# A change to a kernel

A Trainium2 kernel in raw Bass. Each change is traced through the code before it is run; then its result is given, and at the end why.

## The inputs

From the reference program:

~~~python
D_MODEL = 1024
BATCH = 1
SEQ = 256
DEPTH = 2
N_HEADS = 8
QK_NOPE_DIM = 64
QK_ROPE_DIM = 32
V_HEAD_DIM = 64
Q_LORA_RANK = 384
KV_LORA_RANK = 256
ROPE_THETA = 10000.0
Q_BLOCK = 128
CONV_CHANNELS = 512
CONV_WIDTH = 31
POOL_WINDOWS = (2, 4, 8, 16)
POOL_GROUPS = 4
POOL_CHANNELS = 512
POOL_GROUP_DIM = POOL_CHANNELS // POOL_GROUPS
N_BRANCHES = 3
D_FF = -(-8 * D_MODEL // (3 * 256)) * 256
EPS = 1e-6
IN_WIDTHS = (Q_LORA_RANK, KV_LORA_RANK, QK_ROPE_DIM, 2 * CONV_CHANNELS, POOL_CHANNELS, N_BRANCHES * D_MODEL)
D_IN = sum(IN_WIDTHS)
kernel_name = "hybrid_mla_conformer_pool_gated_block"
_drawn_inputs = setup_inputs
def setup_inputs(seed: int = 0) -> dict:
    key = jax.random.key(seed)
    ks = jax.random.split(key, 32)
    L, D = DEPTH, D_MODEL
    def dense(k, shape, fan_in):
        return jax.random.normal(k, shape, jnp.float32) * fan_in ** -0.5
    def gain(k, shape):
        return 1.0 + 0.02 * jax.random.normal(k, shape, jnp.float32)
    x = jax.random.normal(ks[0], (BATCH, SEQ, D), jnp.float32)
    offsets = jax.random.randint(ks[1], (BATCH, 1), 0, 4096, dtype=jnp.int32)
    positions = offsets + jnp.arange(SEQ, dtype=jnp.int32)[None, :]
    return {
        "x": x,
        "positions": positions,
        "mix_norm_pre": gain(ks[2], (L, D)),
        "w_in": dense(ks[3], (L, D, D_IN), D),
        "q_norm": gain(ks[4], (L, Q_LORA_RANK)),
        "w_uq": dense(ks[5], (L, Q_LORA_RANK, N_HEADS * (QK_NOPE_DIM + QK_ROPE_DIM)), Q_LORA_RANK),
        "kv_norm": gain(ks[6], (L, KV_LORA_RANK)),
        "w_uk": dense(ks[7], (L, KV_LORA_RANK, N_HEADS * QK_NOPE_DIM), KV_LORA_RANK),
        "w_uv": dense(ks[8], (L, KV_LORA_RANK, N_HEADS * V_HEAD_DIM), KV_LORA_RANK),
        "w_attn_o": dense(ks[9], (L, N_HEADS * V_HEAD_DIM, D), N_HEADS * V_HEAD_DIM),
        "conv_w": dense(ks[10], (L, CONV_WIDTH, CONV_CHANNELS), CONV_WIDTH),
        "conv_b": 0.02 * jax.random.normal(ks[11], (L, CONV_CHANNELS), jnp.float32),
        "conv_ln_g": gain(ks[12], (L, CONV_CHANNELS)),
        "conv_ln_b": 0.02 * jax.random.normal(ks[13], (L, CONV_CHANNELS), jnp.float32),
        "w_conv_o": dense(ks[14], (L, CONV_CHANNELS, D), CONV_CHANNELS),
        "pool_w": dense(ks[15], (L, POOL_GROUPS, POOL_GROUP_DIM, POOL_GROUP_DIM), POOL_GROUP_DIM),
        "pool_scale": 1.0 + 0.1 * jax.random.normal(ks[16], (L, POOL_CHANNELS), jnp.float32),
        "w_pool_o": dense(ks[17], (L, POOL_CHANNELS, D), POOL_CHANNELS),
        "w_mix_o": dense(ks[18], (L, D, D), D),
        "mix_norm_post": gain(ks[19], (L, D)),
        "ffn_norm_pre": gain(ks[20], (L, D)),
        "w_gate": dense(ks[21], (L, D, D_FF), D),
        "w_up": dense(ks[22], (L, D, D_FF), D),
        "w_down": dense(ks[23], (L, D_FF, D), D_FF),
        "ffn_norm_post": gain(ks[24], (L, D)),
    }
def setup_inputs(seed=0):
    import zlib
    import numpy as np
    out = dict(_drawn_inputs(seed))
    spreads = {}
    factors = {'q_norm': 8.0,
     'kv_norm': 8.0,
     'conv_ln_g': 12.088,
     'conv_ln_b': 21.094,
     'ffn_norm_post': 3.576,
     'pool_scale': 3.719}
    for name, (base, spread) in spreads.items():
        noise = np.random.default_rng([zlib.crc32(name.encode()), seed]).standard_normal(out[name].shape)
        drawn = base * np.exp(spread * noise) if base else spread * noise
        out[name] = __import__('jax').numpy.asarray(drawn.astype(out[name].dtype))
    for name, factor in factors.items():
        out[name] = (out[name] * factor).astype(out[name].dtype)
    return out
~~~

## The kernel

This version passes the check below. Parts that the changes do not touch are left out, as marked.

~~~python
from contextlib import ExitStack
import concourse.bass as bass
import numpy as np
from concourse import mybir
F32 = mybir.dt.float32
F32R = mybir.dt.float32r
I32 = mybir.dt.int32
ALU = mybir.AluOpType
ACT = mybir.ActivationFunctionType
AX_X = mybir.AxisListType.X
P = 128
LAYERS, SEQ, D = 2, 256, 1024
TOK = SEQ // P
KD = D // P
HEADS, NOPE, ROPE, VDIM = 8, 64, 32, 64
QK = NOPE + ROPE
HR = ROPE // 2
Q_RANK, KV_RANK = 384, 256
CONV, TAPS = 512, 31
# ... lines 20 to 22 left out
FT = D_FF // P
# ... lines 24 to 29 left out
WU = 1024
RING = 4
(U_G, U_A, U_CQ, U_CKV, U_Q, U_POOL, U_K, U_V, U_MT, U_GATE, U_POOLO, U_ATTNO, U_CONVO, U_MIX, U_FFN,
 U_LAST, U_DOWN, UNITS) = (0, 4, 8, 12, 16, 19, 23, 24, 25, 26, 50, 54, 58, 62, 70, 110, 114, 136)
# ... lines 34 to 55 left out
    before = PAIR[pair][:PAIR[pair].index(use)]
# ... lines 57 to 59 left out
    return len([u for u in upto if pair == 0 or u not in WIDE])
TP = (["X0", "X1", "X2", "X3", "HC0", "HC1", "CQ0", "CQ1", "CKV0", "CKV1", "Q0", "Q1", "Q2", "Q3", "MT0", "MT1",
       "K0", "K1", "K2", "K3", "P0", "P1", "P2", "P3", "O0", "P4", "P5", "P6", "P7", "O1",
# ... lines 63 to 69 stand in the diff
TP_FULL = (tp_fulls(T_USES - 2), tp_fulls(T_USES - 1))
M_Q, M_D, M_S, M_STAT = 0, 1, 2, 6
M_USES = 7
R_X, R_CQ, R_CKV, R_MIX, R_F, R_DOWN, NSTAT = 0, 2, 4, 6, 8, 10, 12
STAT_WIDTH = [D, D, Q_RANK, Q_RANK, KV_RANK, KV_RANK, D, D, D, D, D, D]
# ... lines 75 to 82 stand in the diff
def after_gate(i):
    half = i // 2
    if i % 2 == 0:
        return (half - 1 if 0 <= half - 1 < STEPS else None, half - 2 if 0 <= half - 2 < STEPS else None, None)
    return None, None, half - 2 if 0 <= half - 2 < STEPS else None
# ... lines 88 to 97 left out
def build(nc, W, par_d, const_d, gain_d, x_d, pos_d, out_d):
    with ExitStack() as ctx:
        def sb(name, shape, dt=F32):
            return ctx.enter_context(nc.sbuf_tensor(name, shape, dt))
        def sem(name):
            return ctx.enter_context(nc.semaphore(name))
        raw = sb("raw", [P, RING, WU])
        w_hi = sb("w_hi", [P, RING, WU], F32R)
        w_lo = sb("w_lo", [P, RING, WU], F32R)
# ... lines 107 to 109 left out
        hT_hi = sb("hT_hi", [P, FT, SEQ], F32R)
        hT_lo = sb("hT_lo", [P, FT, SEQ], F32R)
# ... lines 112 to 115 left out
        hc = sb("hc", [P, TOK, CONV])
        sg = sb("sg", [P, TOK, 512])
        u_sb = sb("u_sb", [P, TOK, 512])
# ... lines 119 to 122 left out
        gates = sb("gates", [P, TOK, 3 * D])
# ... lines 124 to 126 left out
        ident_r = sb("ident_r", [P, P], F32R)
        mask_r = sb("mask_r", [P, SEQ], F32R)
# ... lines 129 to 138 left out
        half = sb("half", [P, 1])
# ... lines 140 to 143 left out
        q_sb, k_sb = qk[:, 0], qk[:, 1]
        qk_flat = qk[:, :, :, :].rearrange("p a t n -> p (a t n)")
        probs = qk_flat[:, 0:1024].rearrange("p (b i n) -> p b i n", b=2, i=2)
# ... lines 147 to 152 stand in the diff
        hid = u_sb
        ident = const[:, K_ID:K_ID + P]
        ones = const[:, K_ONE:K_ONE + P]
        mask = const[:, K_MASK:K_MASK + P]
        acc = ctx.enter_context(nc.psum_tensor("acc", [P, 4, 512], F32))
        tp = ctx.enter_context(nc.psum_tensor("tp", [P, 2, 512], F32))
        misc = ctx.enter_context(nc.psum_tensor("misc", [P, 2, 512], F32))
        raw_in = [sem(f"raw_in{s}") for s in range(RING)]
        hi_done = sem("hi_done")
        lo_done = sem("lo_done")
        pool_lo = sem("pool_lo")
        unit_used = sem("unit_used")
        full = [sem(f"full{b}") for b in range(2)]
        free = [sem(f"free{b}") for b in range(4)]
        tp_full = [sem(f"tp_full{b}") for b in range(2)]
        tp_free = [sem(f"tp_free{b}") for b in range(2)]
        tp_hi = sem("tp_hi")
# ... lines 170 to 176 stand in the diff
        setup = sem("setup")
        ang_ready = sem("ang_ready")
        tables = sem("tables")
        half_set = sem("half_set")
        rhalf_done = sem("rhalf_done")
        mask_in = sem("mask_in")
# ... lines 183 to 214 left out
        def tokens(t):
            return slice(t * P, (t + 1) * P)
        def split3(ap, a):
            return ap.rearrange("p (a b) -> p a b", a=a)
        def f(ap):
            return ap.bitcast(F32)
        def lo_ready(eng, g):
            eng.wait_ge(pool_lo if on_pool(g) else lo_done, lo_count(g))
        def acc_full(eng, l, b, use):
# ... lines 224 to 228 left out
            else:
                eng.wait_ge(unit_used, l * UNITS + LAST_UNIT[pair][use] + 1)
        def acc_freed(eng, l, b, use):
            eng.wait_ge(free[b], l * FREED + freed(b // 2, use) + 1)
        def tp_filled(eng, l, n):
            if TP[n] == "MT1":
                eng.wait_ge(unit_used, l * UNITS + U_MT + 1)
            else:
                eng.wait_ge(tp_full[n % 2], l * TP_FULL[n % 2] + tp_fulls(n))
        def tp_emptied(eng, l, n):
            eng.wait_ge(tp_free[n % 2], l * (T_USES // 2) + n // 2 + 1)
        def hi_stored(eng, l, n):
            eng.wait_ge(tp_hi, l * len(HI_OF) + HI_OF.index(TP[n]) + 1)
        def misc_emptied(eng, l, b, use):
            eng.wait_ge(misc_free[b], l * M_USES + use + 1)
# ... lines 244 to 248 left out
        def _(sp):
            sp.dma_start(x[:, 0, :], x_d[0:P, :]).then_inc(x_in[0], 16)
            sp.dma_start(const[:, 0:K_ONE], const_d[:, 0:K_ONE]).then_inc(const_in, 16)
            sp.dma_start(par[:, :, :], par_d).then_inc(const_in, 16)
            sp.dma_start(pos_i[:, :], pos_d).then_inc(const_in, 16)
# ... lines 254 to 260 stand in the diff
                if l or n:
                    sp.wait_ge(yg_done, l * 8 + n * 4)
                sp.dma_start(gain[:, :], gain_d[l * 2 + n:l * 2 + n + 1, :].to_broadcast((P, D))
                             ).then_inc(gain_in, 16)
            for l in range(LAYERS):
                for u in range(UNITS):
                    load(l, u, unit_width(u))
# ... lines 268 to 271 left out
            for t in range(TOK):
                for h in range(2):
                    sp.wait_ge(x_ready[t], 4 * (LAYERS - 1) + 3 + h)
                    k = slice(512 * h, 512 * (h + 1))
                    sp.dma_start(out_d[t * P:(t + 1) * P, k], x[:, t, k]).then_inc(stored, 16)
            sp.wait_ge(stored, 16 * 2 * TOK)
        @block.tensor
        def _(pe):
            def mm3(out, a_hi, a_lo, b_hi, b_lo, start, stop):
                pe.matmul(out, a_hi, b_hi, start=start, stop=False)
                pe.matmul(out, a_hi, b_lo, start=False, stop=False)
                return pe.matmul(out, a_lo, b_hi, start=False, stop=stop)
            XT, HT = (xT_hi, xT_lo), (hT_hi, hT_lo)
            def tok_mm(g, t, kts, width, banks, srcT, first, last):
                s_hi, s_lo = srcT
                s = g % RING
                for i, kt in enumerate(kts):
                    for j, b in enumerate(banks):
                        c = (i * len(banks) + j) * width
                        mm = mm3(b, s_hi[:, kt, tokens(t)], s_lo[:, kt, tokens(t)],
# ... lines 292 to 294 left out
            for l in range(LAYERS):
# ... lines 296 to 306 left out
                def tp_wait(n):
                    if l * (T_USES // 2) + n // 2:
                        pe.wait_ge(tp_free[n % 2], l * (T_USES // 2) + n // 2)
                def misc_wait(b, use):
                    if l * M_USES + use:
                        pe.wait_ge(misc_free[b], l * M_USES + use)
                def col_group(u0, n, per, width, pair, use, srcT, kt0=0, beside=None, after=None, mid=None):
                    for i in range(n):
                        if beside:
                            beside(i)
                        unit_ready(u0 + i)
                        for t in range(TOK):
                            b = 2 * pair + t
                            if i == 0:
                                bank_free(b, use)
                            if t == 1 and i == n - 1 and mid:
                                mid()
                            kts = [kt0 + i * per + k for k in range(per)]
                            mm = tok_mm(base + u0 + i, t, kts, width, [acc[:, b, 0:width]], srcT,
                                        kt0, kt0 + n * per - 1)
                            if t == 1:
                                mm.then_inc(unit_used, 1)
                            elif i == n - 1:
                                mm.then_inc(full[pair], 1)
                        if after:
                            after(i)
                def transposes(n, blocks):
                    b = n % 2
                    tp_wait(n)
                    for i, (src, rows) in enumerate(blocks):
                        mm = pe.transpose(tp[0:rows, b, i * P:(i + 1) * P], src, ident)
                    mm.then_inc(tp_full[b], 1)
                def x_transposes(l, name, t):
                    for h in range(2):
# ... lines 341 to 346 left out
                        if n // 2:
                            pe.wait_ge(tp_free[b], n // 2)
                        for k in range(4):
                            mm = pe.transpose(tp[:, b, k * P:(k + 1) * P],
                                              x[:, t, (4 * h + k) * P:(4 * h + k + 1) * P], ident)
                        mm.then_inc(tp_full[b], 1)
                def first_group(u0, name, use):
                    for t in range(TOK):
# ... lines 355 to 357 left out
                        for i in range(4):
# ... lines 359 to 362 left out
                            mm = tok_mm(base + u0 + i, t, [2 * i, 2 * i + 1], 512, [acc[:, t, :]], XT, 0, KD - 1)
                            if t == 1:
                                mm.then_inc(unit_used, 1)
                            elif i == 3:
                                mm.then_inc(full[0], 1)
                def wide_group(u0, n, use, srcT, waits, ahead=None):
                    def one(i, t):
# ... lines 370 to 372 left out
                        mm = tok_mm(base + u0 + i, t, [i], 512, [acc[:, 2 * t, :], acc[:, 2 * t + 1, :]],
                                    srcT, 0, n - 1)
                        if t == 1:
                            mm.then_inc(unit_used, 1)
                        elif i == n - 1:
                            mm.then_inc(full[0], 1)
# ... lines 379 to 387 left out
                if l == 0:
                    x_transposes(0, "X", 0)
# ... lines 390 to 396 stand in the diff
                col_group(U_CQ, 4, 2, Q_RANK, 0, "CQ", XT, beside=hc_transposes)
                def cq_transposes(i):
                    if i == 2:
                        for t in range(TOK):
                            acc_freed(pe, l, t, "CQ")
                            transposes(TPN["CQ0"] + t, [(cq[:, t, c * P:(c + 1) * P], P) for c in range(3)])
                col_group(U_CKV, 4, 2, CKV_W, 1, "CKV", XT, beside=cq_transposes)
                for i in range(3):
                    unit_ready(U_Q + i)
                    for t in range(TOK):
# ... lines 407 to 410 left out
                        mm = tok_mm(base + U_Q + i, t, [i], 384, [acc[:, t, 0:384], misc[:, t, 0:384]], HT, 0, 2)
                        if t == 1:
                            mm.then_inc(unit_used, 1)
                        elif i == 2:
                            mm.then_inc(full[0], 1)
# ... lines 416 to 431 left out
                if l == 0:
                    pe.wait_ge(late_in, 16)
                for h in range(2):
                    misc_wait(h, M_D)
                    for g in range(2 * h, 2 * h + 2):
# ... lines 437 to 440 left out
                        mm = pe.matmul(misc[:, h, c + P:c + SEQ], u_sb[:, 1, g * P:(g + 1) * P],
                                       band[:, SEQ:BANDW], start=False, stop=True)
                    mm.then_inc(misc_full[h], 1)
                q_transposes(1)
                col_group(U_V, 1, 2, 512, 1, "V", HT, kt0=H_CKV)
                unit_ready(U_MT)
                for h in range(2):
                    misc_emptied(pe, l, h, M_D)
                    n = TPN["MT0"] + h
# ... lines 450 to 458 stand in the diff
                    if hh == 0:
                        pe.wait_ge(k_roped, l + 1)
                        pe.wait_ge(k_nope, l * TOK + (t + 1))
                    transposes(TPN["K0"] + n, [(k_sb[:, t, h * QK:(h + 1) * QK], QK)
                                               for h in range(4 * hh, 4 * hh + 4)])
                def scores(n):
                    hp, t = n // 2, n % 2
                    keys = (t + 1) * P
                    if n == 0 or n == 4:
                        for k in range(2):
                            tp_emptied(pe, l, TPN["K0"] + n // 2 + k)
                    if l == 0 and n == 0:
                        pe.wait_ge(mask_in, 1)
                    misc_wait(n % 2, M_S + n // 2)
                    pe.matmul(split3(misc[:, n % 2, 0:2 * keys], 2), ident_r[:, :],
                              mask_r[:, SEQ - keys:SEQ].unsqueeze(1).to_broadcast((P, 2, keys)),
# ... lines 475 to 484 stand in the diff
                    pe.wait_ge(exp_done, l * STEPS + (n + 1))
                    transposes(TPN[f"P{n}"], [(probs[:, n % 2, i, k * P:(k + 1) * P], P)
                                              for i in range(2) for k in range(t + 1)])
                def weighted_values(n):
                    hp, t = n // 2, n % 2
                    tp_emptied(pe, l, TPN[f"P{n}"])
                    for i in range(2):
                        h = 2 * hp + i
                        for k in range(t + 1):
                            mm = pe.matmul(misc[:, n % 2, i * VDIM:(i + 1) * VDIM],
                                           pT[:, n % 2, i * (t + 1) + k, :],
                                           v_sb[:, k, h * VDIM:(h + 1) * VDIM], start=k == 0, stop=k == t)
                    mm.then_inc(pv_done, 1)
# ... lines 498 to 523 left out
                def norm_variance():
                    pe.wait_ge(csum_done, l * 4 + 4)
                    misc_wait(1, M_STAT)
                    for t in range(TOK):
                        mm = pe.matmul(misc[:, 1, t:t + 1], csum[:, 1, tokens(t)], ones[:, 0:1],
                                       start=True, stop=True)
                    mm.then_inc(misc_full[1], 1)
                def norm_spread():
                    pe.wait_ge(diag_done, l * TOK + TOK)
                    pe.matmul(misc[:, 1, 0:SEQ], ones, diag[:, :], start=True, stop=True
                              ).then_inc(spread, 1)
                def pool_beside(i):
# ... lines 536 to 547 stand in the diff
                def merged_transposes(h):
                    for t in range(TOK):
                        pe.wait_ge(merged, l * 4 + (2 * h + t + 1))
# ... lines 551 to 558 stand in the diff
                col_group(U_CONVO + 2, 2, 2, 512, 1, "CONVO", HT, kt0=H_CONV, mid=lambda: merged_transposes(0))
                def mix_waits(i):
                    if i == 2:
                        merged_transposes(1)
                    if i % 4 == 0:
                        tp_emptied(pe, l, TPN["M0"] + i // 2)
                        tp_emptied(pe, l, TPN["M0"] + i // 2 + 1)
# ... lines 566 to 585 left out
                wide_group(U_DOWN, FT, "DOWN", HT, down_waits,
                           (lambda: x_transposes(l + 1, "X", 0)) if l + 1 < LAYERS else None)
        @block.scalar
        def _(act):
            act.dma_start(x[:, 1, :], x_d[P:2 * P, :]).then_inc(x_in[1], 16)
            act.preload_act_table(ACT.Sigmoid)
            for l in range(LAYERS):
                base = l * UNITS
                def hi(u):
# ... lines 595 to 600 stand in the diff
                        by = 1.0 if col is None else par[:, l, col:col + 1]
                        ins = act.activation(w_hi[:, s, first:end], raw[:, s, first:end], ACT.Copy, scale=by)
                    ins.then_inc(hi_done, 1)
                def his(first, last):
                    for u in range(first, last):
                        hi(u)
# ... lines 607 to 622 left out
                def hi_T(name, dst, by=1.0):
                    n = TPN[name]
                    tp_filled(act, l, n)
                    w = dst.shape[1] * dst.shape[2]
                    act.activation(dst, split3(tp[0:dst.shape[0], n % 2, 0:w], dst.shape[1]), ACT.Copy, scale=by
                                   ).then_inc(tp_hi, 1)
# ... lines 629 to 659 left out
                his(4, 6)
                bank(0, "G")
                act.activation(sg[:, 0, :], acc[:, 0, :], ACT.Sigmoid, scale=stat(R_X)).then_inc(free[0], 1)
# ... lines 663 to 670 stand in the diff
                    n = TPN["HC0"] + t
# ... lines 672 to 678 stand in the diff
                                   scale=rstd(l, R_X + t)).then_inc(free[t], 1)
                his(16, 17)
                for t in range(TOK):
                    acc_freed(act, l, t, "CQ")
                    square(R_CQ + t, cq[:, t, 0:Q_RANK])
                for t in range(TOK):
                    hi_T(f"CQ{t}", hT_hi[:, H_CQ:H_CQ + 3, tokens(t)])
                his(17, 20)
                for t in range(TOK):
                    bank(2 + t, "CKV")
                    act.activation(cq[:, t, Q_RANK:Q_RANK + CKV_W], acc[:, 2 + t, 0:CKV_W], ACT.Copy,
                                   scale=rstd(l, R_X + t)).then_inc(free[2 + t], 1)
# ... lines 691 to 694 left out
                for t in range(TOK):
                    hi_T(f"CKV{t}", hT_hi[:, H_CKV:H_CKV + 2, tokens(t)])
                if l == 0:
                    act.wait_ge(ang_ready, 1)
                    act.activation(sin2[:, :, 0:HR], ang[:, 4], ACT.Sin, scale=-1.0)
                    act.activation(sin2[:, :, HR:ROPE], ang[:, 4], ACT.Sin)
# ... lines 701 to 710 stand in the diff
                    for t in range(TOK):
                        bank(t, "Q")
                        src, done = ((acc, free), (misc, misc_free))[half_]
                        act.activation(q_sb[:, t, 384 * half_:384 * (half_ + 1)], src[:, t, 0:384], ACT.Copy,
                                       scale=stat(R_CQ + t)).then_inc(done[t], 1)
                his(23, 27)
                for t in range(TOK):
# ... lines 718 to 727 stand in the diff
                    act.activation(k_sb[:, t, :].rearrange("p (h d) -> p h d", h=HEADS)[:, :, 0:NOPE],
                                   acc[:, t, :].rearrange("p (h d) -> p h d", h=HEADS), ACT.Copy,
                                   scale=stat(R_CKV + t)).then_inc(k_nope, 1)
                    act.wait_ge(k_nope, l * TOK + (t + 1))
# ... lines 732 to 740 stand in the diff
                    act.activation(v_sb[:, t, :], acc[:, 2 + t, :], ACT.Copy,
                                   scale=rstd(l, R_CKV + t)).then_inc(free[2 + t], 1)
# ... lines 743 to 748 stand in the diff
                def conv_silu():
                    act.wait_ge(scaled_done, l + 1)
                    for c in range(CT):
                        act.activation(sq[:, c, :], xc[:, c, :], ACT.Silu, scale=par[:, l, C_LG + c:C_LG + c + 1],
                                       bias=par[:, l, C_LB + c:C_LB + c + 1]).then_inc(csilu, 1)
                    act.wait_ge(csilu, l * CT + CT)
                    act.activation(hT_hi[:, H_CONV:H_CONV + CT, :], sq[:, :, :], ACT.Copy).then_inc(conv_hi, 1)
                def store_p(m):
# ... lines 757 to 761 left out
                    act.activation(pT[:, m % 2, 0:blocks, :], split3(tp[:, n % 2, 0:blocks * P], blocks),
                                   ACT.Copy).then_inc(tp_free[n % 2], 1)
                def exponentials(n):
                    keys = (n % 2 + 1) * P
# ... lines 766 to 771 left out
                for i in range(GATES):
# ... lines 773 to 776 left out
                    if i % 4 == 3:
                        pair, branch, h = j % 2, j // 2, j % 2
                        for t in range(TOK):
                            bank(2 * pair + t, f"GATE{j}")
                            act.activation(gates[:, t, branch * D + 512 * h:branch * D + 512 * (h + 1)],
                                           acc[:, 2 * pair + t, :], ACT.Tanh,
                                           scale=rhalf[:, l * TOK + t:l * TOK + t + 1]
# ... lines 784 to 791 stand in the diff
                    s_n, p_n, _ = after_gate(i)
                    if p_n is not None:
# ... lines 794 to 805 stand in the diff
                for t in range(TOK):
                    hi_T(f"M{2 + t}", xT_hi[:, 4:8, tokens(t)], 0.5)
                his(68, 70)
                entry(U_FFN, "F", R_F, "MIX", l, R_MIX, l * 4 + 2)
                his(74, 78)
# ... lines 811 to 841 left out
        def _(dve):
            dve.memset(hcT[:, :, 0:TAPS - 1], 0.0).then_inc(pad_zero, 1)
            dve.wait_ge(const_in, 48)
            def post_norm(l, t, which):
# ... lines 846 to 854 left out
                for h in range(2):
                    k = slice(512 * h, 512 * (h + 1))
# ... lines 857 to 859 left out
            for l in range(LAYERS):
                base = l * UNITS
                def lo(u):
                    g = base + u
                    if on_pool(g):
# ... lines 865 to 870 stand in the diff
                            in1=f(w_hi[:, s, first:end]), op0=ALU.mult, op1=ALU.subtract)
                    if not unit_scales(u):
                        ins = dve.tensor_tensor(w_lo[:, s, 0:width], raw[:, s, 0:width], f(w_hi[:, s, 0:width]),
                                                ALU.subtract)
                    ins.then_inc(lo_done, 1)
                def los(first, last):
                    for u in range(first, last):
                        lo(u)
# ... lines 879 to 884 left out
                def lo_T(name, dst, src_hi):
                    n = TPN[name]
                    hi_stored(dve, l, n)
                    a = dst.shape[1]
                    dve.tensor_tensor(dst, split3(tp[0:dst.shape[0], n % 2, 0:a * dst.shape[2]], a), f(src_hi),
                                      ALU.subtract).then_inc(tp_free[n % 2], 1)
# ... lines 891 to 916 left out
                tapped = [0]
                def taps(count):
                    for c, k in TAP_ORDER[tapped[0]:tapped[0] + count]:
                        i = l * len(TAP_ORDER) + tapped[0]
                        src = hcT[:, c, k:k + SEQ]
                        w = par[:, l, C_CW + c * TAPS + k:C_CW + c * TAPS + k + 1]
                        if k == 0:
                            ins = dve.tensor_scalar(cacc[:, c, :], src, w, par[:, l, C_CB + c:C_CB + c + 1],
                                                    ALU.mult, ALU.add)
                        else:
                            dve.wait_ge(conv_dve, i - CT + 1)
                            ins = dve.scalar_tensor_tensor(out=cacc[:, c, :], in0=src, scalar=w, in1=cacc[:, c, :],
                                                           op0=ALU.mult, op1=ALU.add)
                        ins.then_inc(conv_dve, 1)
                        tapped[0] += 1
# ... lines 932 to 938 left out
                los(3, 11)
                for t in range(TOK):
                    bank(2 + t, "A")
                    acc_freed(dve, l, t, "G")
# ... lines 943 to 965 stand in the diff
                    acc_freed(dve, l, t, "Q")
                    misc_emptied(dve, l, t, M_Q)
                qr = q_sb[:, :, :].rearrange("p t (h d) -> p t h d", h=HEADS)[:, :, :, NOPE:QK]
                rope(qr, qr).then_inc(q_roped, 1)
                los(23, 24)
                taps(3)
                los(24, 25)
# ... lines 973 to 975 left out
                dve.wait_ge(q_roped, l + 1)
                rope(k_sb[:, :, :].rearrange("p t (h d) -> p t h d", h=HEADS)[:, :, :, NOPE:QK],
# ... lines 978 to 998 stand in the diff
                def conv_centre():
                    dve.wait_ge(misc_full[0], l * 2 + 2)
                    dve.tensor_tensor(xc, cacc[:, :, :], misc[:, 0:1, 0:SEQ].to_broadcast((P, CT, SEQ)),
                                      ALU.subtract).then_inc(misc_free[0], 1)
                    misc_emptied(dve, l, 0, M_STAT)
                    dve.sem_inc(centred, 1)
                def conv_var():
                    dve.wait_ge(misc_full[1], l * 2 + 2)
                    dve.tensor_scalar(cvar[:, :], misc[:, 1, 0:TOK], EPS, None, ALU.add).then_inc(var_in, 1)
# ... lines 1008 to 1011 left out
                def conv_scale():
                    dve.wait_ge(spread, l + 1)
                    dve.tensor_tensor(xc, xc, misc[:, 1:2, 0:SEQ].to_broadcast((P, CT, SEQ)),
                                      ALU.mult).then_inc(misc_free[1], 1)
                    misc_emptied(dve, l, 1, M_STAT)
                    dve.sem_inc(scaled_done, 1)
                def conv_parts():
                    dve.wait_ge(conv_hi, l + 1)
                    dve.tensor_tensor(hT_lo[:, H_CONV:H_CONV + CT, :], sq[:, :, :],
                                      f(hT_hi[:, H_CONV:H_CONV + CT, :]), ALU.subtract).then_inc(conv_lo, 1)
                def maxima(n):
                    keys = (n % 2 + 1) * P
# ... lines 1024 to 1026 left out
                def divide(m):
# ... lines 1028 to 1031 left out
                    dve.tensor_tensor(split3(o_sb[:, t, 2 * hp * VDIM:2 * (hp + 1) * VDIM], 2),
                                      split3(misc[:, m % 2, 0:2 * VDIM], 2),
                                      rinv[:, m % 2, :].unsqueeze(2).to_broadcast((P, 2, VDIM)),
# ... lines 1035 to 1044 stand in the diff
                        divide(v_n)
                    lo(U_GATE + 4 + i)
                    if i in O_AFTER:
# ... lines 1048 to 1056 stand in the diff
                    g = gates[:, t, branch * D + 512 * h:branch * D + 512 * (h + 1)]
                    return dve.scalar_tensor_tensor(out=g, in0=g, scalar=1.0, in1=acc[:, b, :],
                                                    op0=ALU.add, op1=ALU.mult)
# ... lines 1060 to 1062 left out
                def merge(h):
                    gate_both(1, h, "CONVO")
                    for t in range(TOK):
                        acc_freed(dve, l, 2 * h + t, "CONVO")
                        dve.wait_ge(summed, l * 4 + (2 * h + t + 1))
                        g = gates[:, t, D + 512 * h:D + 512 * (h + 1)]
# ... lines 1069 to 1091 stand in the diff
                    name = f"M{n}"
                    hi_stored(dve, l, TPN[name])
                    dve.scalar_tensor_tensor(out=xT_lo[:, k, tokens(t)], in0=split3(tp[:, TPN[name] % 2, :], 4),
                                             scalar=0.5, in1=f(xT_hi[:, k, tokens(t)]), op0=ALU.mult,
                                             op1=ALU.subtract).then_inc(tp_free[TPN[name] % 2], 1)
# ... lines 1097 to 1140 left out
        def _(pool):
            pool.memset(half[:, :], -0.5).then_inc(half_set, 1)
# ... lines 1143 to 1149 left out
            def angles():
# ... lines 1151 to 1166 left out
                pool.sem_inc(ang_ready, 1)
            for l in range(LAYERS):
# ... lines 1169 to 1178 left out
                def lo(u):
                    g = base + u
                    assert on_pool(g)
                    s = g % RING
                    pool.wait_ge(hi_done, g + 1)
                    pool.tensor_tensor(w_lo[:, s, :], raw[:, s, :], f(w_hi[:, s, :]), ALU.subtract
                                       ).then_inc(pool_lo, 1)
                if l == 0:
                    lo(1)
                    lo(3)
                    pool.dma_start(const[:, K_ONE:NCONST], const_d[:, K_ONE:NCONST]).then_inc(late_in, 16)
# ... lines 1190 to 1216 left out
                pool.wait_ge(conv_dve, (l + 1) * len(TAP_ORDER))
# ... lines 1218 to 1231 left out
                lo(U_FFN)
                lo(U_FFN + 1)
                norm(R_MIX + 1)
                lo(U_FFN + 3)
                norm(R_F)
                norm(R_F + 1)
            norm(R_DOWN, LAYERS - 1)
            norm(R_DOWN + 1, LAYERS - 1)
def unit_width(u):
    if U_CQ <= u < U_CKV:
        return 2 * Q_RANK
    if U_CKV <= u < U_Q:
        return 2 * CKV_W
    if U_Q <= u < U_POOL:
        return HEADS * QK
    return 512 if u == U_MT else WU
def weight_stream(a):
    out = np.zeros((LAYERS, UNITS, P, WU), np.float32)
    def put(u0, w, per):
        L, K, n = w.shape
# ... lines 1252 to 1319 left out
~~~

## The check

Each version is built for the chip and then run in the instruction-level simulator with its race detector on. The run must end, and the outputs must be finite and agree with the reference within bounds. A version can fail by a data race, a semaphore race, a deadlock, NaN or inf, wrong values, a read of memory that it has not written, or a refusal by the build. The simulator fills memory that was never written with NaN and refuses most reads of bytes that still belong to an earlier tile. The race detector takes semaphore waits and drains, with what follows from them, as order. Queue order serves between TensorE's matmuls and transposes, except in the row-tile case below; on another engine it does not order a compute instruction's write after an earlier compute instruction's read, whatever the distance. It also counts as data races, when nothing orders them, two engines on one PSUM bank and 32-partition quadrant, reads included; two matmuls from different row tiles of one tiling mode into one bank and quadrant; and two Pool instructions in which different Q7 cores both read or both write the same 16 partitions, the cores being counted from each operand's start partition. A wait on an engine's compute instruction covers its earlier compute instructions. Most reads of SBUF or PSUM bytes last written under another tensor's name are refused, padding included.

## Change 1, to the kernel above

~~~diff
--- before.py
+++ after.py
@@ -63,7 +63,7 @@
        "M0", "M1", "M2", "M3", "F0", "F1", "F2", "F3"] + [f"H{i}" for i in range(10)] + ["HL0", "HL1"])
 TPN = {name: n for n, name in enumerate(TP)}
 T_USES = len(TP)
-HI_OF = [n for n in TP if n[:2] != "HC" and n[0] != "P"]
+HI_OF = [n for n in TP if n[:2] != "HC" and n[0] not in "PQK"]
 MUL_OF = [n for n in TP if n[0] in "XF"]
 def tp_fulls(n):
     return len([i for i in range(n % 2, n + 1, 2) if TP[i] != "MT1"])
@@ -75,8 +75,7 @@
 C_PRE, C_PREF, C_QN, C_KVN, C_PS, C_CB, C_LG, C_LB, C_CW, NPAR = 0, 8, 16, 19, 21, 25, 29, 33, 37, 161
 K_ID, K_FREQ, K_ONE, K_MASK, K_BAND, NCONST = 0, 128, 144, 272, 400, 1936
 BANDW = SEQ + P
-H_CQ, H_CKV, H_D, H_POOL, H_Q = 0, 3, 5, 9, 13
-H_K, H_O, H_CONV = 0, 13, 17
+H_CQ, H_CKV, H_O, H_POOL, H_CONV = 0, 3, 5, 9, 13
 STEPS = HEADS // 2 * TOK
 TAP_ORDER = [(c, k) for k in range(TAPS) for c in range(CT)]
 GATES = 24
@@ -147,6 +146,10 @@
         pT = qk_flat[:, 1024:2048].rearrange("p (b i n) -> p b i n", b=2, i=4)
         o_sb = qk_flat[:, 2048:3072].rearrange("p (t n) -> p t n", t=TOK)
         junk = qk_flat[:, 0:D]
+        pooled = sg[:, :, :].rearrange("p t n -> p (t n)").rearrange("p (g n) -> p g n", g=4)
+        q_t = [gates[:, hh, 2 * D:3 * D].rearrange("p (h s) -> p h s", h=4) for hh in range(2)]
+        k_t = [buf[:, :, :].rearrange("p t n -> p (t n)").rearrange("p (h s) -> p h s", h=4)
+               for buf in (u_sb, hc)]
         rope_a, rope_b = hc[:, 0, :], hc[:, 1, :]
         xc = hc[:, :, :].rearrange("p t n -> p (t n)").rearrange("p (c n) -> p c n", c=CT)
         sq = sg[:, :, :].rearrange("p t n -> p (t n)").rearrange("p (c n) -> p c n", c=CT)
@@ -170,7 +173,6 @@
         mul_done = sem("mul_done")
         misc_full = [sem(f"misc_full{b}") for b in range(2)]
         misc_free = [sem(f"misc_free{b}") for b in range(2)]
-        d_hi = sem("d_hi")
         const_in = sem("const_in")
         late_in = sem("late_in")
         x_in = [sem(f"x_in{t}") for t in range(TOK)]
@@ -254,7 +256,10 @@
             def load(l, u, width):
                 g = l * UNITS + u
                 if g >= RING:
-                    lo_ready(sp, g - RING)
+                    if (g - RING) % UNITS == U_MT:
+                        sp.wait_ge(unit_used, g - RING + 1)
+                    else:
+                        lo_ready(sp, g - RING)
                 sp.dma_start(raw[:, g % RING, 0:width], W[g * P:(g + 1) * P, 0:width]
                              ).then_inc(raw_in[g % RING], 16)
             def load_gain(l, n):
@@ -390,7 +395,7 @@
                 first_group(U_G, "X", "G")
                 col_group(U_A, 4, 2, 512, 1, "A", XT)
                 def hc_transposes(i):
-                    if i == 2:
+                    if i == 1:
                         for t in range(TOK):
                             acc_freed(pe, l, 2 + t, "A")
                             transposes(TPN["HC0"] + t, [(hc[:, t, c * P:(c + 1) * P], P) for c in range(CT)])
@@ -450,9 +455,8 @@
                     tp_wait(n)
                     for g in range(2 * h, 2 * h + 2):
                         s = (base + U_MT) % RING
-                        mm = mm3(tp[:, n % 2, (g % 2) * SEQ:(g % 2 + 1) * SEQ],
-                                 w_hi[:, s, g * P:(g + 1) * P], w_lo[:, s, g * P:(g + 1) * P],
-                                 hT_hi[:, H_D + g, :], hT_lo[:, H_D + g, :], True, True)
+                        mm = pe.matmul(tp[:, n % 2, (g % 2) * SEQ:(g % 2 + 1) * SEQ], raw[:, s, g * P:(g + 1) * P],
+                                       pooled[:, g, :], start=True, stop=True)
                     mm.then_inc(tp_full[n % 2] if h == 0 else unit_used, 1)
                 def k_transposes(n):
                     hh, t = n // 2, n % 2
@@ -475,10 +479,8 @@
                               start=True, stop=False)
                     for i in range(2):
                         h = 2 * hp + i
-                        q = slice(t * P, (t + 1) * P)
-                        mm = mm3(misc[:, n % 2, i * keys:(i + 1) * keys],
-                            hT_hi[0:QK, H_Q + h, q], hT_lo[0:QK, H_Q + h, q],
-                            hT_hi[0:QK, H_K + h, 0:keys], hT_lo[0:QK, H_K + h, 0:keys], False, i == 1)
+                        mm = pe.matmul(misc[:, n % 2, i * keys:(i + 1) * keys], q_t[h // 4][0:QK, h % 4, tokens(t)],
+                                       k_t[h // 4][0:QK, h % 4, 0:keys], start=False, stop=i == 1)
                     mm.then_inc(s_done, 1)
                 def p_transposes(n):
                     t = n % 2
@@ -536,12 +538,9 @@
                     if i == 0:
                         for h in range(2):
                             tp_emptied(pe, l, TPN["MT0"] + h)
-                    if i == 1:
                         norm_mean()
-                def attn_beside(i):
+                def norm_beside(i):
                     if i == 0:
-                        for half in range(2):
-                            tp_emptied(pe, l, TPN[f"O{half}"])
                         norm_variance()
                     if i == 1:
                         norm_spread()
@@ -551,8 +550,10 @@
                         transposes(TPN["M0"] + 2 * h + t, [(gates[:, t, (4 * h + k) * P:(4 * h + k + 1) * P], P)
                                                            for k in range(4)])
                 col_group(U_POOLO, 2, 2, 512, 0, "POOLO", HT, kt0=H_POOL, beside=pool_beside)
-                col_group(U_POOLO + 2, 2, 2, 512, 1, "POOLO", HT, kt0=H_POOL)
-                col_group(U_ATTNO, 2, 2, 512, 0, "ATTNO", HT, kt0=H_O, beside=attn_beside)
+                col_group(U_POOLO + 2, 2, 2, 512, 1, "POOLO", HT, kt0=H_POOL, beside=norm_beside)
+                for half in range(2):
+                    tp_emptied(pe, l, TPN[f"O{half}"])
+                col_group(U_ATTNO, 2, 2, 512, 0, "ATTNO", HT, kt0=H_O)
                 col_group(U_ATTNO + 2, 2, 2, 512, 1, "ATTNO", HT, kt0=H_O)
                 pe.wait_ge(conv_lo, l + 1)
                 col_group(U_CONVO, 2, 2, 512, 0, "CONVO", HT, kt0=H_CONV)
@@ -595,6 +596,9 @@
                     g = base + u
                     s, width = g % RING, unit_width(u)
                     act.wait_ge(raw_in[s], 16 * (g // RING + 1))
+                    if u == U_MT:
+                        act.sem_inc(hi_done, 1)
+                        return
                     if g >= RING:
                         act.wait_ge(unit_used, g - RING + 1)
                     for first, end, col in unit_scales(u) or [(0, width, None)]:
@@ -663,8 +667,8 @@
                 his(6, 8)
                 bank(1, "G")
                 act.activation(sg[:, 1, :], acc[:, 1, :], ACT.Sigmoid, scale=stat(R_X + 1)).then_inc(free[1], 1)
-                act.preload_act_table(ACT.Tanh)
-                his(8, 13)
+                act.preload_act_table(ACT.Tanh if l else ACT.Sin)
+                his(8, 12)
                 if l == 0:
                     act.wait_ge(pad_zero, 1)
                 for t in range(TOK):
@@ -672,7 +676,7 @@
                     tp_filled(act, l, n)
                     act.activation(hcT[:, :, TAPS - 1 + t * P:TAPS - 1 + (t + 1) * P],
                                    split3(tp[:, n % 2, :], CT), ACT.Copy).then_inc(tp_free[n % 2], 1)
-                his(13, 16)
+                his(12, 16)
                 for t in range(TOK):
                     bank(t, "CQ")
                     act.activation(cq[:, t, 0:Q_RANK], acc[:, t, 0:Q_RANK], ACT.Copy,
@@ -701,10 +705,6 @@
                     act.activation(cos2[:, :, 0:HR], ang[:, 5], ACT.Sin)
                     act.activation(cos2[:, :, HR:ROPE], ang[:, 5], ACT.Sin).then_inc(tables, 1)
                     act.preload_act_table(ACT.Tanh)
-                    act.activation(ident_r[:, :], ident, ACT.Copy)
-                    act.wait_ge(late_in, 16)
-                    act.activation(mask_r[:, 0:P], ident, ACT.Copy, scale=0.0)
-                    act.activation(mask_r[:, P:SEQ], mask, ACT.Copy).then_inc(mask_in, 1)
                 his(22, 23)
                 act.wait_ge(ssq_done, l * NSTAT + R_MIX)
                 for half_ in range(2):
@@ -718,10 +718,14 @@
                     bank(2 + t, "POOL")
                     act.activation(u_sb[:, t, :], acc[:, 2 + t, :], ACT.Copy,
                                    scale=rstd(l, R_X + t)).then_inc(free[2 + t], 1)
-                def hi_q(hh):
-                    for t in range(TOK):
-                        hi_T(f"Q{2 * hh + t}", hT_hi[0:QK, H_Q + 4 * hh:H_Q + 4 * hh + 4, tokens(t)])
-                hi_q(0)
+                def store_T(name, dst):
+                    n = TPN[name]
+                    tp_filled(act, l, n)
+                    act.activation(dst, split3(tp[0:QK, n % 2, :], 4), ACT.Copy).then_inc(tp_free[n % 2], 1)
+                def store_q(hh):
+                    for t in range(TOK):
+                        store_T(f"Q{2 * hh + t}", q_t[hh][0:QK, :, tokens(t)])
+                store_q(0)
                 his(27, 28)
                 for t in range(TOK):
                     bank(t, "K")
@@ -732,9 +736,9 @@
                     act.sem_inc(free[t], 1)
                 for h in range(2):
                     act.wait_ge(misc_full[h], l * 2 + 1)
-                    act.activation(hT_hi[:, H_D + 2 * h:H_D + 2 * h + 2, :], split3(misc[:, h, :], 2),
-                                   ACT.Copy).then_inc(d_hi, 1)
-                hi_q(1)
+                    act.activation(pooled[:, 2 * h:2 * h + 2, :], split3(misc[:, h, :], 2),
+                                   ACT.Copy).then_inc(misc_free[h], 1)
+                store_q(1)
                 his(28, 29)
                 for t in range(TOK):
                     bank(2 + t, "V")
@@ -743,6 +747,11 @@
                 his(29, 30)
                 for h in range(2):
                     hi_T(f"MT{h}", hT_hi[:, H_POOL + 2 * h:H_POOL + 2 * h + 2, :])
+                if l == 0:
+                    act.activation(ident_r[:, :], ident, ACT.Copy)
+                    act.wait_ge(late_in, 16)
+                    act.activation(mask_r[:, 0:P], ident, ACT.Copy, scale=0.0)
+                    act.activation(mask_r[:, P:SEQ], mask, ACT.Copy).then_inc(mask_in, 1)
                 def conv_square():
                     act.wait_ge(centred, l + 1)
                     act.activation(sq[:, :, :], xc, ACT.Square).then_inc(sq_done, 1)
@@ -784,8 +793,7 @@
                                            ).then_inc(free[2 * pair + t], 1)
                     if i < 2:
                         for n in range(2 * i, 2 * i + 2):
-                            k = slice(H_K + 4 * i, H_K + 4 * i + 4)
-                            hi_T(f"K{n}", hT_hi[0:QK, k, tokens(n % 2)])
+                            store_T(f"K{n}", k_t[i][0:QK, :, tokens(n % 2)])
                     if i in O_AFTER:
                         half_ = O_AFTER.index(i)
                         hi_T(f"O{half_}", hT_hi[:, H_O + 2 * half_:H_O + 2 * half_ + 2, :])
@@ -794,12 +802,12 @@
                         store_p(p_n)
                     if s_n is not None:
                         exponentials(s_n)
-                act.preload_act_table(ACT.Silu)
-                his(54, 55)
+                    if i == 18:
+                        act.preload_act_table(ACT.Silu)
                 conv_square()
-                his(55, 59)
+                his(54, 57)
                 conv_silu()
-                his(59, 65)
+                his(57, 65)
                 for t in range(TOK):
                     hi_T(f"M{t}", xT_hi[:, 0:4, tokens(t)], 0.5)
                 his(65, 68)
@@ -865,6 +873,9 @@
                         return
                     s, width = g % RING, unit_width(u)
                     dve.wait_ge(hi_done, g + 1)
+                    if u == U_MT:
+                        dve.sem_inc(lo_done, 1)
+                        return
                     for first, end, col in unit_scales(u) or []:
                         ins = dve.scalar_tensor_tensor(
                             out=w_lo[:, s, first:end], in0=raw[:, s, first:end], scalar=par[:, l, col:col + 1],
@@ -943,23 +954,28 @@
                     stat_ready(dve, l, R_X + t)
                     dve.scalar_tensor_tensor(out=hc[:, t, :], in0=acc[:, 2 + t, :], scalar=rstd(l, R_X + t),
                                              in1=sg[:, t, :], op0=ALU.mult, op1=ALU.mult).then_inc(free[2 + t], 1)
-                los(11, 14)
+                los(11, 12)
                 for t in range(TOK):
                     tp_emptied(dve, l, TPN["HC0"] + t)
+                taps(4)
+                los(12, 13)
                 taps(3)
-                los(14, 16)
-                taps(3)
+                for u in range(13, 16):
+                    lo(u)
+                    taps(2)
                 los(16, 17)
                 for t in range(TOK):
                     lo_T(f"CQ{t}", hT_lo[:, H_CQ:H_CQ + 3, tokens(t)], hT_hi[:, H_CQ:H_CQ + 3, tokens(t)])
                 los(17, 18)
+                taps(1)
                 for u in range(18, 22):
                     lo(u)
                     taps(2)
                 for t in range(TOK):
                     lo_T(f"CKV{t}", hT_lo[:, H_CKV:H_CKV + 2, tokens(t)], hT_hi[:, H_CKV:H_CKV + 2, tokens(t)])
+                taps(3)
                 los(22, 23)
-                taps(3)
+                taps(2)
                 if l == 0:
                     dve.wait_ge(tables, 1)
                 for t in range(TOK):
@@ -978,21 +994,9 @@
                      cq[:, :, k0:k0 + ROPE].unsqueeze(2)).then_inc(k_roped, 1)
                 los(25, 26)
                 taps(3)
-                los(26, 27)
-                def lo_q(hh):
-                    for t in range(TOK):
-                        k = slice(H_Q + 4 * hh, H_Q + 4 * hh + 4)
-                        lo_T(f"Q{2 * hh + t}", hT_lo[0:QK, k, tokens(t)], hT_hi[0:QK, k, tokens(t)])
-                lo_q(0)
-                los(27, 28)
-                taps(2)
-                for h in range(2):
-                    dve.wait_ge(d_hi, l * 2 + (h + 1))
-                    k = slice(H_D + 2 * h, H_D + 2 * h + 2)
-                    dve.tensor_tensor(hT_lo[:, k, :], split3(misc[:, h, :], 2), f(hT_hi[:, k, :]),
-                                      ALU.subtract).then_inc(misc_free[h], 1)
-                lo_q(1)
-                los(28, 30)
+                for u in range(26, 30):
+                    lo(u)
+                    taps(3)
                 for h in range(2):
                     k = slice(H_POOL + 2 * h, H_POOL + 2 * h + 2)
                     lo_T(f"MT{h}", hT_lo[:, k, :], hT_hi[:, k, :])
@@ -1035,10 +1039,6 @@
                                       ALU.mult).then_inc(misc_free[m % 2], 1)
                 for i in range(GATES):
                     s_n, _, v_n = after_gate(i)
-                    if i < 2:
-                        for n in range(2 * i, 2 * i + 2):
-                            k = slice(H_K + 4 * i, H_K + 4 * i + 4)
-                            lo_T(f"K{n}", hT_lo[0:QK, k, tokens(n % 2)], hT_hi[0:QK, k, tokens(n % 2)])
                     if s_n is not None:
                         maxima(s_n)
                     if v_n is not None:
@@ -1048,9 +1048,8 @@
                         half_ = O_AFTER.index(i)
                         k = slice(H_O + 2 * half_, H_O + 2 * half_ + 2)
                         lo_T(f"O{half_}", hT_lo[:, k, :], hT_hi[:, k, :])
-                    if i >= 2:
-                        taps(4)
-                taps(len(TAP_ORDER) - tapped[0])
+                    taps(4)
+                assert tapped[0] == len(TAP_ORDER), tapped
                 def gate(branch, h, t, use):
                     b = 2 * h + t
                     bank(b, use)
@@ -1069,23 +1068,21 @@
                         dve.tensor_tensor(gates[:, t, 512 * h:512 * (h + 1)], g,
                                           gates[:, t, 2 * D + 512 * h:2 * D + 512 * (h + 1)],
                                           ALU.add).then_inc(merged, 1)
-                los(54, 55)
                 conv_centre()
-                los(55, 56)
+                los(54, 56)
                 gate_both(2, 0, "POOLO")
-                los(56, 58)
                 conv_var()
+                los(56, 57)
+                conv_scale()
                 gate_both(2, 1, "POOLO")
-                los(58, 59)
-                conv_scale()
-                los(59, 60)
+                conv_parts()
+                los(57, 59)
                 gate_both(0, 0, "ATTNO")
-                los(60, 62)
-                conv_parts()
+                los(59, 61)
                 gate_both(0, 1, "ATTNO")
-                los(62, 64)
+                los(61, 63)
                 merge(0)
-                los(64, 65)
+                los(63, 65)
                 def lo_m(n):
                     h, t = n // 2, n % 2
                     k = slice(4 * h, 4 * h + 4)
~~~

### Trace

1. The hunks in order.
- `HI_OF` now drops names starting with P, Q, K. Touches `tp_hi` counts.
- Slot map: `H_CQ, H_CKV, H_O, H_POOL, H_CONV = 0, 3, 5, 9, 13`; H_D, H_Q, H_K go.
- Views: `pooled` on sg, `q_t` on gates columns 2D:3D, `k_t` on u_sb and hc.
- `d_hi` removed.
- `load`: a U_MT slot is reused after `unit_used`.
- hc transposes at i == 1.
- MT: one fp32 matmul from raw and `pooled`. Scores: fp32 matmul from `q_t`, `k_t`.
- `norm_mean` moves to i == 0, `norm_variance`/`norm_spread` to POOLO's second group; O waits stand before ATTNO.
- `hi(U_MT)` and DVE `lo(U_MT)` become bare sem_incs.
- ACT: Sin preload, his splits, mask_r later, store_T, pooled copy, Silu preload.
- DVE: taps redistributed, lo_q, pooled lo, K lo removed, conv steps reordered.

2. Tap count. `TAP_ORDER` is 31 × CT, CT = 512/128 = 4, so 124. New: 4 + 3 + 3·2 = 13; taps(1) = 14; 4·2 = 22; taps(3) = 25; taps(2) = 27; kept taps(3) after los(23,24) = 30; after los(25,26) taps(3) = 33; u in 26..29, 4·3 = 45; 24 gates · 4 = 96, giving 141. That exceeds 124 by 17, but the slice `TAP_ORDER[tapped[0]:tapped[0]+count]` clips, so tapped ends at 124 and the assert holds. Clipping issues no extra instruction. In gate trips 79/4 rounds to 20, so the taps end by i = 19.

3. hcT readiness. taps(4) comes after `tp_emptied(HC0+t)` for both t, and the pad was waited on by ACT before its hcT copies; hcT is complete. The first four taps are k = 0 for c 0..3 and write cacc; the fifth waits conv_dve i−3. In layer 1 cacc is rewritten while conv_centre of layer 0 read it on the same DVE, with `misc_emptied(dve, l, 0, M_STAT)` after it, so that is ordered.

4. Do hc transposes at i == 1 of U_CQ deadlock? They need A freed, which DVE does after los(3,11), i.e. units 3..10; `lo(10)` needs hi(10), which needs unit_used ≥ 7 and is within his(8,12). ACT then waits for HC before hi(12). PE at i=1 (unit 9) sits before unit 9's matmuls, so units 0..8 are used. Hi(11) waits unit_used ≥ 8, fine. lo(10) needs raw(10), loaded after lo(6). hi(10) needs used 7. Fine. ACT his(8,12) does not need unit 9. HC transposes run, ACT copies, DVE los(11,12) then waits emptied. `his(8,12)` covers hi(11), so los(11,12) proceeds. No cycle. HC transposes use tp after X; tp_wait order is unchanged, with TP order HC0, HC1, CQ0.

5. U_MT = 25 slots. Base 136 per layer, 136 % 4 = 0, so slot 25 % 4 = 1. `hi` for it does only raw_in wait and sem_inc. The sem_inc follows ACT's earlier hi increments; is a bare sequencer increment ordered after hi(24)'s engine one? `sem_inc` may fire while hi(24)'s activation is in flight, so hi_done ≥ base+25 could be met by different increments. How is sem_inc used in the passing code: `act.sem_inc(free[t], 1)` follows `act.wait_ge(k_nope, ...)`, and `misc_emptied` stands before `dve.sem_inc(centred, 1)`. Both drain first by a wait. Here the author guards nothing visibly.

6. Test the race on hi_done. his(23,27) issues hi(23), hi(24), sem_inc for 25, hi(26). Between hi(24)'s activation `.then_inc(hi_done, 1)` and the bare increment only `act.wait_ge(raw_in[s], ...)` stands, on unit 25's DMA. That DMA is issued once `lo_ready(sp, 21)` holds, which orders nothing about hi(24). So hi_done, at base+24 after hi(23), can reach base+25 by the sem_inc while hi(24) still runs. DVE `lo(24)` waits `hi_done, g+1` = base+25, then reads `f(w_hi[:, 0, ...])` for unit 24 (slot 0). Unit 24 is U_V; los(24,25) takes it on DVE. The PSUM page of the Trainium skill says a sequencer-only increment waits only for dispatch of prior instructions, not their completion, so it can fire early.

7. Does something else drain ACT between? hi(24) itself waits `unit_used, g − RING + 1` before its activation, which is earlier than the activation. Nothing between hi(24)'s activation and the sem_inc waits on hi_done or any later effect. Could `sem_inc` itself be a drain in this builder? In the passing code `dve.sem_inc(scaled_done, 1)` follows `misc_emptied(dve, l, 1, M_STAT)`, a wait on the DVE's own `misc_free` just incremented; `pool.sem_inc(ang_ready, 1)` has its preceding lines left out. That self-wait pattern shows that a bare sem_inc is not treated as a completion signal.

8. The same at DVE. `lo(U_MT)`: `dve.wait_ge(hi_done, g + 1)` then `dve.sem_inc(lo_done, 1)`. los(24,25) precedes, then k waits and `rope(...).then_inc(k_roped, 1)`, then los(25,26). Rope's inner lines are left out, but between lo(24) and the sem_inc stands `dve.wait_ge(q_roped, l + 1)`, whose producer on DVE comes before lo(24), so it does not cover it. The k rope is several dependent DVE instructions, whose internal waits would cover lo(24); those lines are unseen. The finding rests on hi_done.

9. Storage of the views. `q_t[hh]` is gates[:, hh, 2048:3072], 4·256, filled by `store_q` and read until the last scores; gate branch 2 writes there by j = 4, 5, i = 19, 23. after_gate(18) gives s_n = 8, out of STEPS = 8, so scores end at n = 7 with i = 16; the tanh comes later. In layer 1 old gates are long merged. `k_t[0]` is u_sb, overwritten by K0 at i = 0 after the pool matmuls read u_sb; MT's wait chain through misc_full covers that. `k_t[1]` is hc, shared with rope_a/rope_b; K transposes wait k_roped. hc is later `xc`, written by conv_centre after the DVE's gate loop. These close.

10. `pooled` on sg: ACT writes after A freed. MT matmul waits misc_emptied(M_D), now incremented by ACT's pooled copy, so RAW closes. fp32 against raw fp32 is legal. `raw` reload waits `unit_used ≥ g−RING+1`, and MT's h == 1 increments unit_used; closes. Scores mix an F32R opening matmul with fp32 ones, all fp32 PSUM and on one PE queue. mask_r is written with mask_in before scores.

11. Conv: conv_var after gate_both(2,0), norm_variance beside POOLO+2 i = 0, needing csum via unseen Pool/ACT lines. PE at POOLO+2 waits csum_done, which follows conv_square; that needs only conv_centre, which needs norm_mean at i = 0, before unit 50. DVE then los(54,56), needing hi(54,55), which need used 51 and 52; those are issued before norm_variance. conv_scale needs spread at i = 1; los(56,57) needs hi(56), unit_used 53, which is unit 52, finished at i = 0. Closes.

12. Weighing. The one open fault is in step 6: a bare increment on hi_done can stand in for the activation's own, meeting the wait of lo(24), with no wait between. It is structural, on every schedule a detector inspects. The riskiest other reading is that ACT's `sem_inc` counts as ordered behind its queue, which would leave a pass. The forecast is a semaphore race on hi_done, ahead of any resulting data race on w_hi.

Verdict before the run: it fails with a semaphore race (chance of passing: 42 in 100).

### Result

The version failed with a semaphore race.

~~~text
SemaphoreRace: Activation (I-5315) increments semaphore 104:hi_done from 25 to 26 and is not ordered after DVE (I-6702)'s wait for it >= 23, which can be met by Activation (I-5292) (incremented it to 23) and also by this update: on hardware the wait may pass after either.
~~~

## Trying a fix

Step 6 found it: I-5315 is unit 25's bare `sem_inc` (25 to 26); I-5292 is `hi(22)`, I-6702 `lo(22)`'s wait. Units 22 to 24 are exposed, not only 24. A self-wait on `hi_done` supplies the order; step 8's `lo_done` increment gets its own.

~~~diff
--- before.py
+++ after.py
@@ -598,4 +598,5 @@
                     act.wait_ge(raw_in[s], 16 * (g // RING + 1))
                     if u == U_MT:
+                        act.wait_ge(hi_done, g)
                         act.sem_inc(hi_done, 1)
                         return
@@ -875,4 +876,5 @@
                     dve.wait_ge(hi_done, g + 1)
                     if u == U_MT:
+                        dve.wait_ge(lo_done, lo_count(g) - 1)
                         dve.sem_inc(lo_done, 1)
                         return
~~~

Exactly g increments of `hi_done` precede unit g, so the wait puts the bare increment after all that earlier waits counted, in both layers. `lo_count(g) - 1` does the same on DVE, provided that the left-out count includes g, as its use in `lo_ready` implies. Both waits look back on their own queue, so no cycle arises. The remaining risk is a second fault in the new views or the moved norm steps, whose Pool side is left out. Chance of passing: 77 in 100.

The patched version passed the check.

The pass confirms the `hi_done` order: the added wait cures the fault in the program, though the patched version was not run on a chip. No run tested either wait alone; the `lo_done` wait may add more order than needed, since the left-out lines of `rope` may already supply it. `lo_count` is left out; its including `g` was inferred from `lo_ready`.

## Why change 1 failed

The deciding rule is on the Trainium skill's PSUM page: semaphore ops run on the sequencer, which waits only until earlier instructions are dispatched, not complete. Before the change, unit 25's increment rode on an ACT activation, which signals at its own completion, behind the earlier ones. By the skill page a chip could be harmed: DVE could subtract an unfinished `w_hi` (not run).

The trace in hindsight. The forecast was right. Steps 5 and 6 decided it. Step 6 worked the race with `hi(24)` and `lo(24)`; the message names an earlier pair, by the same mechanism. Step 7's question, whether the builder's `sem_inc` drains the engine, is settled: the checker does not treat it so. Step 8's twin on `lo_done` rested on the left-out lines of `rope`; the message does not reach it, and the patched version guards that increment with a wait of its own. Step 11 also rested on left-out lines for `csum_done`; the patch leaves that code alone, and the patched version passed.

To carry over. When an engine instruction that raised a counting semaphore is replaced by a bare `sem_inc`, check each wait on that semaphore that does not count the new increment: the increment must be ordered after that wait, or after the completion of the increments that the wait counted.
